# Two-layer encoder trunk with bidirectional gated recurrence and differential attention heads

A Trainium2 kernel in raw Bass, and a series of changes to it. Each change is traced through the code, then its result is given.

The kernel runs two layers of sixteen heads, eight gated-recurrence heads and eight attention heads, and each layer's projections are cut into weight units. SP loads the units into two `w_raw` buffers, ACT and DVE split each into a high and a low part in three `w_hi`/`w_lo` buffers, and PE multiplies them into two `proj` accumulators. ACT and DVE evacuate the results, the gate and rotary inputs going through the two slots of `stage`, and DVE turns those into `gate_f` and `gates` for the head's own computation. Each engine is a separate instruction stream. Semaphores with running counts, such as `lo_cut`, `unit_done`, `evacuated` and `stage_read`, order the writes and reads between and within the engines.

## The inputs

The reference program's inputs, by name, type and shape:

~~~text
x: float32 [1, 512, 1024]
meta_tokens: float32 [16, 1024]
norm_g: float32 [2, 1024]
w_in: float32 [2, 1024, 9216]
hg_lb_logits: float32 [2, 2, 1024]
hg_norm_g: float32 [2, 128]
diff_lambda: float32 [2, 4, 64]
diff_subln_g: float32 [2, 128]
w_out: float32 [2, 2048, 1024]
final_norm_g: float32 [1024]
~~~

## The kernel

This version passes the check below. Parts that the changes do not touch are left out, as marked.

~~~python
import math
from contextlib import ExitStack
import concourse.bass as bass
import numpy as np
from concourse import mybir
P = 128
DEPTH = 2
D_MODEL = 1024
N_META = 16
SEQ = 512
T = N_META + SEQ
HALF = T // 2
HG_HEADS = 8
AT_HEADS = 8
AT_HEAD_DIM = 64
HEADS = HG_HEADS + AT_HEADS
KT = D_MODEL // P
IN_TILES = 9216 // P
OUT_TILES = D_MODEL // P
NORM_EPS = 1e-6
F_FLOOR = 1e-30
ROPE_THETA = 10000.0
N_CHUNKS = SEQ // P
LEVELS = 8
META_LEVELS = 5
HG_TILES = ("zf", "zb", "q", "v", "g")
AT_TILES = ("aq", "ak", "av", "ag")
LAST = DEPTH - 1
SCALED = ("zf", "zb", "q", "v", "g", "av", "ag")
REAL_ONLY = ("q", "g", "aq", "ag", "outA", "outB", "outC")
STAGE_USE = {"zf": 0, "zb": 1, "g": 2, "aq": 0, "ak": 1, "ag": 2}
TOTALS_AT = {}
# ... lines 33 to 36 left out
TOTALS = _at
EARLY_TILES = 4
EARLY_K = KT - 1
def layer_units():
    units = []
    for c in range(HEADS):
        units += [(what, c, i, c - 1) for i, what in enumerate(HG_TILES if c < HG_HEADS else AT_TILES)]
        if c == HG_HEADS + 1:
            units += [("outA", c, j, c - 1) for j in range(OUT_TILES)]
# ... lines 46 to 49 left out
UNITS = layer_units()
LAYER_UNITS = len(UNITS)
FIRST_UNIT = {c: next(i for i, u in enumerate(UNITS) if u[1] == c and u[0] != "outA") for c in range(HEADS)}
OUT_A_END = max(i for i, u in enumerate(UNITS) if u[0] == "outA") + 1
OUT_B = UNITS.index(("outB", HEADS, 0, HEADS - 1))
OUT_LATE = OUT_B + EARLY_TILES
OUT_C = OUT_LATE + 2
TILE_ORDER = (EARLY_TILES, EARLY_TILES + 1, *range(EARLY_TILES), *range(EARLY_TILES + 2, OUT_TILES))
CUT_AFTER = {OUT_C: range(EARLY_TILES + 2), OUT_C + 1: (EARLY_TILES + 2,), OUT_C + 2: (EARLY_TILES + 3,)}
TURN_KEYS = LEVELS + 1
HG_STEPS = LEVELS + 5
KF, KB, QB, QF = range(4)
TURNS = LEVELS - 1
READY = LEVELS + 1
AT_STEPS = 2 * 6 + 1
HG_FEED = (2, 3, 3, 3, 3, 3, 4, 4, 3, 3, 3, 4, 2)
AT_FEED = (3, 3, 3, 2, 2, 3, 2, 3, 2, 3, 2, 2, 2)
LAST_FEED = (3, 3, 3, 3, 2, 2, 2, 2, 2, 2, 2, 1, 1)
STACK_AFTER = {FIRST_UNIT[c] + (12 if c == HG_HEADS + 1 else 6): c - HG_HEADS for c in range(HG_HEADS, HEADS)}
def steps_of(c):
    return HG_STEPS if c < HG_HEADS else AT_STEPS
def mix_step(c):
    return HG_STEPS - 2 if c < HG_HEADS else 2 if c == HG_HEADS else 3
def stack_steps(l, c):
    last = 2 * query_chunks(l) - 1
    return (LEVELS, TURN_KEYS + 1) if c < HG_HEADS else (last, last + 1)
def low_steps(l, c):
    last = 2 * query_chunks(l) - 1
    return (TURN_KEYS + 1, TURN_KEYS + 2) if c < HG_HEADS else (last + 1, last + 1)
def share_fed(c, s):
    shares = HG_FEED if c < HG_HEADS else AT_FEED if c < HEADS - 1 else LAST_FEED
    return sum(shares[:s + 1]) / sum(shares)
def fed_units(c):
    fed = [i for i, u in enumerate(UNITS) if u[3] == c]
    return fed[0], fed[-1] + 1
def pieces_per_unit(c):
    return EARLY_K if c == HEADS - 1 else KT
def fed_pieces(c):
# ... lines 88 to 95 left out
def pieces_by(c, s):
    if s < 0:
        return 0
    first, last = fed_units(c)
    pieces = (last - first) * pieces_per_unit(c)
    return round(share_fed(c, s) * pieces)
def units_after(c, s):
    earlier, now = pieces_by(c, s - 2), pieces_by(c, s - 1)
    last = {i: at for at, (i, _) in enumerate(fed_pieces(c))}
    return [i for i, at in last.items() if earlier <= at < now]
def unit_of(tile):
    return next(i for i, u in enumerate(UNITS) if u[0] == "outB" and u[2] == tile)
def short(l, what):
    return l == LAST and what in REAL_ONLY
def query_chunks(l):
    return N_CHUNKS + (l < LAST)
def before(a, full, per):
    return full * min(a, LAST * per) + (full - 1) * max(a - LAST * per, 0)
def turned(n):
    return before(n, 2, HEADS)
def gated_by(l, what, c):
    at = l * (3 * HG_HEADS + AT_HEADS)
    if what == "ag":
        return at + 3 * HG_HEADS + c - HG_HEADS + 1
    return at + 3 * c + STAGE_USE[what] + 1
def units_left(c):
    return units_after(c, steps_of(c)) if c >= 0 else ()
def landed():
    steps = {}
    for c in range(HEADS):
        for s in range(steps_of(c) + 1):
            for i in units_after(c, s):
                steps[i] = HG_STEPS * c + s
    return steps
LANDED = landed()
def raised():
    steps, taken = {}, set()
    for i, at in sorted(LANDED.items()):
        while at in taken:
            at += 1
        steps[i] = at
        taken.add(at)
    return steps
RAISED = raised()
def late_by(c, s, steps):
    return [i for i in LANDED if LANDED[i] + steps.get(UNITS[i][0], steps["any"]) == HG_STEPS * c + s]
def units_taken(c, s):
    return late_by(c, s, {"av": 0 if c == HG_HEADS else 1, "any": 0})
def units_gated(c, s):
    return [i for i in late_by(c, s, {"any": 1}) if UNITS[i][0] in ("zf", "zb", "g", "ag")]
def units_raised(c, s):
    return [i for i in RAISED if RAISED[i] == HG_STEPS * c + s]
def units_cut(c, s):
    return [i for i in RAISED if RAISED[i] + 1 == HG_STEPS * c + s]
def units_followed(c, s):
    wide = c == HG_HEADS
    return late_by(c, s, {"ak": 2 if wide else 1, "ag": 2 if wide else 3, "outA": 0, "outB": 0, "any": 2})
def split_turn(c, i):
    return c == HG_HEADS or c > HG_HEADS + 1 and UNITS[i][0] == "ak"
def turns_finished(c, s):
    return [i for i in units_followed(c, s - 1) if UNITS[i][0] in ("aq", "ak") and split_turn(c + 1, i)]
def encoder_trunk(nc, x_t, w_units, norm_g, lb_logits, hg_gain, lambdas, at_gain, final_g,
                  level_masks, identity, rope, out_t):
# ... lines 159 to 161 left out
    ALU = mybir.AluOpType
    ACT = mybir.ActivationFunctionType
    X = mybir.AxisListType.X
    N_RAW = 2
    N_CUT = 3
    ctx = ExitStack()
    with ctx:
        def sb(name, shape, dt=f32):
            return ctx.enter_context(nc.sbuf_tensor(name, shape, dt))
        def sem(name):
            return ctx.enter_context(nc.semaphore(name))
# ... lines 173 to 187 left out
        g_at = sb("g_at", [P, DEPTH])
        lb = sb("lb", [P, DEPTH, 2 * HG_HEADS])
        one_minus_lb = sb("one_minus_lb", [P, DEPTH, 2 * HG_HEADS])
        lb_work = sb("lb_work", [P, 4, 2 * HG_HEADS])
        lam_sum = sb("lam_sum", [P, DEPTH, 2])
        lam = sb("lam", [P, DEPTH])
        stage = sb("stage", [P, 2, 2, T])
        gate_f = sb("gate_f", [P, 3, T])
        totals = sb("totals", [P, 2, TOTALS])
# ... lines 197 to 202 left out
        q_level = sb("q_level", [P, 2, T])
        q_stack = sb("q_stack", [P, 2, T], f32r)
        k_stack = sb("k_stack", [P, 2, T], f32r)
        k_low = sb("k_low", [P, 2, T], f32r)
        gates = sb("gates", [P, 2, T])
        v_t = sb("v_t", [P, T])
        v_main = sb("v_main", [P, N_CHUNKS, P])
        v_meta = sb("v_meta", [P, P])
        cols = sb("cols", [P, 2 * N_CHUNKS, P])
        state_f = sb("state_f", [P, N_CHUNKS, P])
        state_b = sb("state_b", [P, N_CHUNKS, P])
        lam_in = state_f[:, :, :].rearrange("p a (b d) -> p a b d", b=2)
        lam_prod = state_b[:, 0:DEPTH, :].rearrange("p a (b d) -> p (a b) d", b=2)
        score = sb("score", [P, N_CHUNKS, P])
        score_meta = sb("score_meta", [P, P])
        o_rows = sb("o_rows", [P, N_CHUNKS + 1, P])
        o_sums = sb("o_sums", [P, N_CHUNKS + 1])
        o_inv = sb("o_inv", [P, N_CHUNKS + 1])
        minus_half = sb("minus_half", [P, N_CHUNKS + 1])
        mixed_t = sb("mixed_t", [P, T])
        sq = mixed_t
        rms_inv = sb("rms_inv", [P, T])
        eps_count = sb("eps_count", [P, 1])
        warm = sb("warm", [P, 1])
        neg_max = sb("neg_max", [P, 2, 2])
        row_sum = sb("row_sum", [P, 2, 2])
        row_inv = sb("row_inv", [P, 2, 2])
        proj = [ctx.enter_context(nc.psum_tensor(f"proj{i}", [P, 2, 512], f32)) for i in range(2)]
        pair = ctx.enter_context(nc.psum_tensor("pair", [P, 2, 512], f32))
        main = ctx.enter_context(nc.psum_tensor("main", [P, 512], f32))
        meta = ctx.enter_context(nc.psum_tensor("meta", [P, 512], f32))
        consts_in = sem("consts_in")
        masks_in = sem("masks_in")
        tables_in = sem("tables_in")
        x_in = [sem(f"x_in{k}") for k in range(KT)]
        gain_in = sem("gain_in")
        raw_in = [sem(f"raw_in{i}") for i in range(N_RAW)]
        out_stored = sem("out_stored")
        ones_set = sem("ones_set")
        pads_set = sem("pads_set")
        hi_cut = sem("hi_cut")
        lo_cut = sem("lo_cut")
        unit_done = sem("unit_done")
        evacuated = [sem(f"evacuated{i}") for i in range(2)]
        stage_read = sem("stage_read")
        qk_ready = sem("qk_ready")
        k_widened = sem("k_widened")
        k_copied = sem("k_copied")
        q_copied = sem("q_copied")
        level_done = sem("level_done")
        level_read = sem("level_read")
        meta_read = sem("meta_read")
        v_turned = sem("v_turned")
        v_ready = sem("v_ready")
        k_turned = sem("k_turned")
        k_ready = sem("k_ready")
        kv_done = sem("kv_done")
        states_ready = sem("states_ready")
        o_done = sem("o_done")
        sq_ready = sem("sq_ready")
        o_taken = sem("o_taken")
        o_inv_ready = sem("o_inv_ready")
        o_scaled = sem("o_scaled")
        o_turned = sem("o_turned")
# ... lines 267 to 282 left out
        u_hi_ready = sem("u_hi_ready")
        gated = sem("gated")
        tables_scaled = sem("tables_scaled")
        u_lo_ready = sem("u_lo_ready")
# ... lines 287 to 298 left out
        def tile_order(l):
            return TILE_ORDER if l > 0 else tuple(range(KT))
        def wait_tile(eng, n, k):
# ... lines 302 to 306 left out
            else:
                t = (n - 1) * LAYER_UNITS + (OUT_C if tile == EARLY_TILES - 1 else unit_of(tile))
                eng.wait_ge(evacuated[t % 2], evac_count(t))
        halves = (slice(0, HALF), slice(HALF, T))
        comps = (slice(0, AT_HEAD_DIM), slice(AT_HEAD_DIM, P))
        both = slice(0, HALF)
        def chunk(c):
            return slice(N_META + c * P, N_META + (c + 1) * P)
        def evac_count(t):
            return t // 2 + 1
        def last_out(l, j):
            return pair if j % 2 == 0 else proj[(l * LAYER_UNITS + OUT_C) % 2]
        def squares(j):
            return slice((j % N_CHUNKS) * P, (j % N_CHUNKS + 1) * P)
        def two(ap):
            return ap.rearrange("p (h n) -> p h n", h=2)
        def block_half(x, m, half):
            first = 0 if m < N_META else N_META
            return x[:, :, first:T].rearrange("p a (b h m) -> p a b h m", h=2, m=m)[:, :, :, half, :]
        def block_totals(a, m, half):
            n = (T if m <= N_META else SEQ) // m
            skip = 1 if m == N_META else 0
            src = gate_f[:, a, 0:T] if m == 1 else \
                totals[:, a, TOTALS_AT[m] + skip:TOTALS_AT[m] + n]
            return src.rearrange("p a (b h) -> p a b h", h=2)[:, :, :, half]
        def grown(l, what, bank):
            return bank[:, 0, 0:SEQ] if short(l, what) else bank[:, :, both]
        def rows_of(l, what, x):
            return x[:, N_META:T] if short(l, what) else two(x)
        def tokens(l, what):
            return slice(N_META if short(l, what) else 0, T)
        def normed(n):
            return slice(N_META if n == DEPTH else 0, T)
        def normed_halves(n):
            return ((0, slice(0, SEQ), normed(n)),) if n == DEPTH else \
                tuple((b, both, keys) for b, keys in enumerate(halves))
        def u_out(k):
            if k < 4:
                return decay[:, k, N_META:T]
            return ops[:, 0, k - 4, N_META:T]
        def halves_of(c, first, m, cols_at, n):
            at = ops[:, c % 2, first, cols_at:cols_at + n]
            return bass.AP(tensor=at.tensor, offset=at.offset,
                           ap=[[8 * T, P], [2 * m, n // (2 * m)], [T + m, 2], [1, m]])
        def moved_halves(c, first, m):
            at = 0 if m < N_META else N_META
            whole = halves_of(c, first, m, at, T - at)
            part, blocks, half, one = whole.ap
            return bass.AP(tensor=whole.tensor, offset=whole.offset, ap=[part, half, blocks, one])
        def facing_totals(m, first):
            at = gate_f[:, :, 0:T] if m == 1 else totals[:, :, TOTALS_AT[m]:TOTALS]
            skip = 1 if m == N_META else 0
            n_pairs = (T if m < N_META else SEQ) // (2 * m)
            across = at.ap[1][0]
            start, stride = (skip + 1, across - 1) if first == KF else (across + skip + 1, -across - 1)
            return bass.AP(tensor=at.tensor, offset=at.offset + start,
                           ap=[at.ap[0], [stride, 2], [2, n_pairs], [0, m]])
        block = ctx.enter_context(nc.Block())
        @block.sync
        def _(sp):
            def stack_other(a):
                sp.wait_ge(stack_lo, 4 * a + 2)
                for comp, rows in enumerate(comps):
                    sp.dma_start(q_stack[comps[1 - comp], comp, :].bitcast(f32), gate_f[rows, 2, :])\
                        .then_inc(stacked, 16)
                sp.wait_ge(stack_hi, 4 * (a + 1))
                for comp, rows in enumerate(comps):
                    sp.dma_start(k_stack[comps[1 - comp], comp, :].bitcast(f32),
                                 k_stack[rows, comp, :].bitcast(f32)).then_inc(stacked, 16)
            sp.dma_start(g_in[:, :, :], norm_g).then_inc(gain_in, 16)
            sp.dma_start(h[:, 0, :], x_t[:, 0, :]).then_inc(x_in[0], 16)
            for u in range(DEPTH * LAYER_UNITS):
                if u == 1:
                    for k in range(1, KT):
                        sp.dma_start(h[:, k, :], x_t[:, k, :]).then_inc(x_in[k], 16)
                if u == N_RAW:
                    for dst, src in ((ident[:, :], identity), (lb[:, :, :], lb_logits), (g_hg[:, :], hg_gain),
                                     (g_at[:, :], at_gain), (g_final[:, :], final_g),
                                     (lam_in[:, :, :, :], lambdas)):
                        sp.dma_start(dst, src).then_inc(consts_in, 16)
                if u == N_RAW + 1:
                    sp.dma_start(masks[:, :, :], level_masks).then_inc(masks_in, 16)
                    sp.dma_start(cos_sin[:, :, :], rope).then_inc(tables_in, 16)
                if u == LAYER_UNITS:
                    sp.wait_ge(stage_read, 3 * HEADS)
                    sp.dma_start(cos_sin[:, :, :], rope).then_inc(tables_in, 16)
                if u >= N_RAW:
                    sp.wait_ge(lo_cut, u - N_RAW + 1)
                sp.dma_start(w_raw[:, u % N_RAW, :, :], w_units[u]).then_inc(raw_in[u % N_RAW], 16)
                if u % LAYER_UNITS in STACK_AFTER:
                    stack_other(u // LAYER_UNITS * AT_HEADS + STACK_AFTER[u % LAYER_UNITS])
            for k in range(KT):
                sp.wait_ge(out_ready, k + 1)
                sp.dma_start(out_t[k], u_out(k)).then_inc(out_stored, 16)
            sp.wait_ge(out_stored, 16 * KT)
        @block.gpsimd
        def _(pool):
            pool.memset(ones[:, :], 1.0).then_inc(ones_set, 1)
            pool.memset(eps_count[:, :], D_MODEL * NORM_EPS).then_inc(ones_set, 1)
            pool.memset(o_sums[:, :], 0.0).then_inc(ones_set, 1)
            pool.memset(minus_half[:, :], -0.5).then_inc(ones_set, 1)
            pool.memset(v_meta[:, :], 0.0).then_inc(pads_set, 1)
            pool.memset(score_meta[:, :], 0.0).then_inc(pads_set, 1)
            pool.memset(cols[:, 7, :], 0.0).then_inc(pads_set, 1)
            pool.memset(o_rows[:, N_CHUNKS, :], 0.0).then_inc(pads_set, 1)
            pool.memset(k_low[:, :, :].bitcast(f32), 0.0).then_inc(pads_set, 1)
            def invert_rms(n):
                pool.wait_ge(sq_ready, n + 1)
# ... lines 415 to 421 left out
            def cut_mixed(n):
                pool.wait_ge(mix_hi_ready, n + 1)
                ts = tokens(n // HEADS, "outA")
                pool.tensor_tensor(mix_lo[:, n % 8, ts], mixed_t[:, ts],
                                   mix_hi[:, n % 8, ts].bitcast(f32), ALU.subtract)\
                    .then_inc(mix_lo_ready, 1)
# ... lines 428 to 435 left out
        def _(act):
            own = [0]
            first_squares = [0]
            def step(ins):
                own[0] += 1
                ins.then_inc(act_step, 1)
                return own[0]
            def cut_high(u):
                act.wait_ge(raw_in[u % N_RAW], 16 * (u // N_RAW + 1))
                if u >= N_CUT:
                    act.wait_ge(unit_done, u - N_CUT + 1)
                act.activation(w_hi[:, u % N_CUT, :, :], w_raw[:, u % N_RAW, :, :], ACT.Copy)\
                    .then_inc(hi_cut, 1)
            def square_h(n, k):
                wait_tile(act, n, k)
                if k >= 4:
                    act.wait_ge(h_sq_added, n * (KT - 2) + max(k - 4, 1))
                act.activation(decay[:, k % 4, normed(n)], h[:, tile_order(n)[k], normed(n)], ACT.Square)\
                    .then_inc(h_sq, 1)
            def cut_u_high(l, k):
# ... lines 456 to 460 left out
                wait_tile(act, l, k)
                act.activation(u_hi[:, tile, :], h[:, tile, :], ACT.Copy, scale=g_in[:, l, tile:tile + 1])\
                    .then_inc(u_hi_ready, 1)
            def root(n):
                act.wait_ge(h_sq_summed, n + 1)
                if n == DEPTH:
                    act.activation(rms_inv[:, normed(n)], pair[:, 0, 0:SEQ], ACT.Sqrt, bias=eps_count[:, :])\
                        .then_inc(root_ready, 1)
                else:
                    act.activation(two(rms_inv[:, :]), pair[:, :, both], ACT.Sqrt, bias=eps_count[:, :])\
                        .then_inc(root_ready, 1)
            def load_root_table():
                step(act.activation(warm[:, :], eps_count[:, :], ACT.Sqrt))
            def raise_next(t):
                if t + N_CUT < DEPTH * LAYER_UNITS:
                    cut_high(t + N_CUT)
            def evacuate(l, i):
                what, c, j, _ = UNITS[i]
                t = l * LAYER_UNITS + i
                if what in ("aq", "ak"):
                    use = (l * HEADS + c) * 3 + STAGE_USE[what]
                    act.wait_ge(unit_done, t + 1)
                    if use >= 2:
                        act.wait_ge(stage_read, use - 1)
                    act.activation(rows_of(l, what, stage[:, use % 2, 0, :]), grown(l, what, proj[t % 2]), ACT.Copy,
                                   scale=AT_HEAD_DIM ** -0.5 if what == "aq" else 1.0)\
                        .then_inc(evacuated[t % 2], 1)
            def gate(l, i):
                what, c, _, _ = UNITS[i]
                t = l * LAYER_UNITS + i
                use = (l * HEADS + c) * 3 + STAGE_USE[what]
                a, b = (stage[:, use % 2, x, tokens(l, what)] for x in range(2))
                if what in ("zf", "zb"):
                    d = 0 if what == "zf" else 1
                    row = d * HG_HEADS + c
                    act.wait_ge(evacuated[t % 2], evac_count(t))
                    w = step(act.activation(b, a, ACT.Sigmoid, scale=-1.0))
                    act.activation(a, a, ACT.Sigmoid).then_inc(gated, 1)
                    if t == 0:
                        act.wait_ge(bounds_ready, 1)
                    act.wait_ge(act_step, w)
                    act.activation(ops[:, c % 2, (KF, KB)[d], :], b, ACT.Copy,
                                   scale=one_minus_lb[:, l, row:row + 1]).then_inc(k_scaled, 1)
                elif what in ("g", "ag"):
                    act.wait_ge(evacuated[t % 2], evac_count(t))
                    if what == "g":
                        act.activation(a, b, ACT.Sigmoid).then_inc(gated, 1)
                    else:
                        act.activation(a, b, ACT.Tanh, scale=0.5).then_inc(gated, 1)
            def copy_v(n):
                act.wait_ge(v_turned, n + 1)
                step(act.activation(v_main[:, :, :], main[:, :].rearrange("p (c n) -> p c n", c=4), ACT.Copy))
                act.activation(v_meta[0:N_META, :], meta[0:N_META, 0:P], ACT.Copy).then_inc(v_ready, 1)
            def scale_output(n):
                act.wait_ge(o_inv_ready, n + 1)
                chunks = query_chunks(n // HEADS)
                for j in range(chunks):
                    rows = P if j < N_CHUNKS else N_META
                    ins = act.activation(o_rows[0:rows, j, :], o_rows[0:rows, j, :], ACT.Copy,
                                         scale=o_inv[0:rows, j:j + 1])
                    if j < chunks - 1:
                        step(ins)
                    else:
                        ins.then_inc(o_scaled, 1)
            def copy_diagonal(g):
                act.wait_ge(level_done, g * LEVELS + 1)
                act.activation(score[:, :, :], pair[:, 0, :].rearrange("p (c n) -> p c n", c=N_CHUNKS),
                               ACT.Copy).then_inc(level_read, 1)
# ... lines 529 to 539 left out
            def copy_queries(g, c, lv):
                act.wait_ge(qk_ready, g * READY + lv + 1)
                if lv > 2:
                    act.wait_ge(level_done, g * LEVELS + lv - 1)
                m = 2 ** (lv - 1)
                first = 0 if m < N_META else N_META
                dst = q_level[:, lv % 2, first:T].rearrange("p (b h m) -> p b h m", h=2, m=m)
                act.activation(dst, halves_of(c, QB, m, first, T - first), ACT.Copy).then_inc(q_copied, 1)
# ... lines 548 to 598 left out
            def attend(l, c, s):
                n, a = l * HEADS + c, l * AT_HEADS + c - HG_HEADS
                i, comp = s // 2, s % 2
                chunks, chunks_before = query_chunks(l), before(a, 5, AT_HEADS)
                if comp == 1 and i == chunks - 1:
                    copy_turned(a, i - 1, chunks_before)
                if i < chunks:
# ... lines 606 to 609 left out
                    act.activation(two(decay[0:rows, 2 * (i % 2) + comp, :]), pair[0:rows, :, both],
                                   ACT.Exp, bias=neg_max[0:rows, i % 2, comp:comp + 1],
                                   accum_out=row_sum[0:rows, i % 2, comp:comp + 1]).then_inc(exp_done, 1)
                if s == 1:
                    copy_v(n)
                if comp == 0 and 2 <= i < 2 + chunks:
# ... lines 616 to 621 left out
                    inv = row_inv[0:rows, j % 2, 0:1]
                    act.activation(o_rows[0:rows, j, :], meta[0:rows, 0:P], ACT.Copy, scale=inv)\
                        .then_inc(pv_read if j < chunks - 1 else o_taken, 1)
                    if j < chunks - 1:
                        act.wait_ge(pv_read, before(a, 4, AT_HEADS) + j + 1)
                    else:
                        act.wait_ge(o_taken, n + 1)
# ... lines 629 to 638 left out
            def stack_high(l, c, i):
                act.wait_ge(stage_read, 3 * (l * HEADS + c) + i + 1)
                for comp, rows in enumerate(comps):
                    act.activation((q_stack, k_stack)[i][rows, comp, :], gate_f[rows, i, :], ACT.Copy)\
                        .then_inc(stack_hi, 1)
            def round_mixed(l, c):
                n = l * HEADS + c
                if c >= HG_HEADS:
                    act.wait_ge(unit_done, l * LAYER_UNITS + OUT_A_END)
                act.wait_ge(mixed, n + 1)
                ts = tokens(l, "outA")
                act.activation(mix_hi[:, c % 8, ts], mixed_t[:, ts], ACT.Copy).then_inc(mix_hi_ready, 1)
# ... lines 651 to 703 left out
        def _(dve):
            own = [0]
            def step(ins):
                own[0] += 1
                ins.then_inc(dve_step, 1)
                return own[0]
            def after(w):
                dve.wait_ge(dve_step, w)
            made = {}
# ... lines 713 to 724 left out
            def prepare_lower_bounds():
# ... lines 726 to 742 left out
                for l in range(DEPTH):
                    init = 0.8 - 0.6 * math.exp(-0.3 * l)
                    w = step(dve.tensor_tensor(lam[:, l:l + 1], lam_sum[:, l, 0:1], lam_sum[:, l, 1:2],
                                               ALU.subtract))
                    after(w)
                    step(dve.tensor_scalar(lam[:, l:l + 1], lam[:, l:l + 1], -1.0, -init, ALU.mult, ALU.add))
                    step(dve.tensor_scalar(g_at[:, l:l + 1], g_at[:, l:l + 1],
                                           math.sqrt(P) * (1.0 - init) * 0.5, None, ALU.mult))
                step(dve.tensor_scalar(g_hg[:, :], g_hg[:, :], math.sqrt(P), None, ALU.mult))
                w = step(dve.tensor_scalar(g_final[:, :], g_final[:, :], math.sqrt(D_MODEL), None, ALU.mult))
                after(w)
            def cut_low(u):
                dve.wait_ge(hi_cut, u + 1)
                dve.tensor_tensor(w_lo[:, u % N_CUT, :, :], w_raw[:, u % N_RAW, :, :],
                                  w_hi[:, u % N_CUT, :, :].bitcast(f32), ALU.subtract).then_inc(lo_cut, 1)
            def cut_after(l, units):
                for i in units:
                    if l * LAYER_UNITS + i + N_CUT < DEPTH * LAYER_UNITS:
                        cut_low(l * LAYER_UNITS + i + N_CUT)
            def add_squares(n, k):
                dve.wait_ge(h_sq, n * KT + k + 1)
                if k > 1:
                    dve.wait_ge(h_sq_added, n * (KT - 2) + k - 1)
                ts = normed(n)
                dve.tensor_tensor(sq[:, ts], decay[:, 0, ts] if k == 1 else sq[:, ts], decay[:, k % 4, ts],
                                  ALU.add).then_inc(h_sq_added, 1)
            def invert_roots(n):
                dve.wait_ge(root_ready, n + 1)
                after(step(dve.reciprocal(rms_inv[:, normed(n)], rms_inv[:, normed(n)])))
            def cut_u_low(l, k):
                tile = tile_order(l)[k]
                wait_tile(dve, l, k)
                dve.wait_ge(u_hi_ready, l * KT + k + 1)
                dve.scalar_tensor_tensor(u_lo[:, tile, :], h[:, tile, :], g_in[:, l, tile:tile + 1],
                                         u_hi[:, tile, :].bitcast(f32), ALU.mult, ALU.subtract)\
                    .then_inc(u_lo_ready, 1)
            def scale_tables(l):
                dve.wait_ge(tables_in, 16 * (l + 1))
                dve.tensor_tensor(cos_sin[:, :, :], cos_sin[:, :, :],
                                  rms_inv[:, :].unsqueeze(1).to_broadcast([P, 2, T]), ALU.mult)\
                    .then_inc(tables_scaled, 1)
                dve.wait_ge(tables_scaled, l + 1)
            def evacuate(l, i):
                what, c, _, _ = UNITS[i]
                if what not in SCALED:
                    return
                t = l * LAYER_UNITS + i
                g = l * HG_HEADS + c
                dve.wait_ge(unit_done, t + 1)
                use = (l * HEADS + c) * 3 + STAGE_USE.get(what, 0)
                if what in ("zf", "zb", "g", "ag") and use >= 2:
                    dve.wait_ge(stage_read, use - 1)
                if what in ("zf", "zb", "g"):
                    if 2 * g + (what == "g") > 0:
                        dve.wait_ge(k_scaled, 2 * g + (what == "g"))
                    dst = stage[:, use % 2, 1 if what == "g" else 0, :]
                elif what == "ag":
                    dst = stage[:, use % 2, 1, :]
                elif what == "q":
                    if g > 0:
# ... lines 803 to 809 left out
                dve.tensor_tensor(rows_of(l, what, dst), grown(l, what, proj[t % 2]), rows_of(l, what, rms_inv),
                                  ALU.mult).then_inc(evacuated[t % 2], 1)
            def norm_out():
                invert_roots(DEPTH)
                for k in range(KT):
                    dve.scalar_tensor_tensor(u_out(k), h[:, k, N_META:T], g_final[:, k:k + 1],
                                             rms_inv[:, N_META:T], ALU.mult, ALU.mult).then_inc(out_ready, 1)
            def follow(l, i):
                what, c, j, _ = UNITS[i]
                t = l * LAYER_UNITS + i
                n = l * HEADS + c
                if what in ("outA", "outB"):
                    dve.wait_ge(unit_done, t + 1)
                    sums = rows_of(l, what, h[:, j, :])
                    dve.tensor_tensor(sums, sums, grown(l, what, proj[t % 2]), ALU.add)\
                        .then_inc(evacuated[t % 2], 1)
                    return
                if what in ("q", "v", "av"):
                    return
                if what == "outC":
                    for tile in range(EARLY_TILES):
                        first = l * LAYER_UNITS + unit_of(tile)
                        dve.wait_ge(evacuated[first % 2], evac_count(first))
                        if tile < EARLY_TILES - 1:
                            dve.wait_ge(last_done, l * (EARLY_TILES - 1) + tile + 1)
# ... lines 835 to 837 left out
                        dve.tensor_tensor(sums, sums, grown(l, what, last_out(l, tile)), ALU.add)\
                            .then_inc(last_added if tile < EARLY_TILES - 1 else evacuated[t % 2], 1)
                        add_squares(l + 1, TILE_ORDER.index(tile) - 1)
                    return
                use = n * 3 + STAGE_USE[what]
                if what in ("aq", "ak"):
                    dve.wait_ge(evacuated[t % 2], evac_count(t))
                else:
                    dve.wait_ge(gated, gated_by(l, what, c))
                if use:
                    dve.wait_ge(stage_read, use)
                ts = tokens(l, what)
                a, b = stage[:, use % 2, 0, ts], stage[:, use % 2, 1, ts]
                if what in ("zf", "zb"):
                    d = 0 if what == "zf" else 1
                    row = d * HG_HEADS + c
                    oml = one_minus_lb[:, l, row:row + 1]
                    w = step(dve.tensor_scalar(a, a, oml, lb[:, l, row:row + 1], ALU.mult, ALU.add))
                    after(w)
                    dve.tensor_scalar(gate_f[:, d, :], a, F_FLOOR, None, ALU.max)\
                        .then_inc(stage_read, 1)
                elif what == "g":
                    dve.tensor_tensor(gates[:, c % 2, ts], a, b, ALU.mult).then_inc(stage_read, 1)
                elif what == "ag":
                    dve.scalar_tensor_tensor(gates[:, c % 2, ts], a, 1.0, b, ALU.add, ALU.mult)\
                        .then_inc(stage_read, 1)
                else:
                    made["swapped"] = step(dve.stream_shuffle(b, a, [r ^ 1 for r in range(32)]))
                    after(made["swapped"])
                    step(dve.tensor_tensor(a, a, cos_sin[:, 0, ts], ALU.mult))
                    if not split_turn(c, i):
                        finish_turn(l, i)
            def finish_turn(l, i):
                what, c, _, _ = UNITS[i]
                use = (l * HEADS + c) * 3 + STAGE_USE[what]
                ts = tokens(l, what)
                a, b = stage[:, use % 2, 0, ts], stage[:, use % 2, 1, ts]
                after(made["swapped"])
                w = step(dve.tensor_tensor(b, b, cos_sin[:, 1, ts], ALU.mult))
                after(w)
                if c > HG_HEADS:
                    dve.wait_ge(stack_lo, 4 * (l * AT_HEADS + c - HG_HEADS))
                dve.tensor_tensor(gate_f[:, 0 if what == "aq" else 1, ts], a, b, ALU.add).then_inc(stage_read, 1)
            def stack_low(a, i):
                for comp, rows in enumerate(comps):
                    dve.wait_ge(stack_hi, 4 * a + 2 * i + comp + 1)
                    low = gate_f[rows, 2, :] if i == 0 else k_low[rows, comp, :]
                    dve.tensor_tensor(low, gate_f[rows, i, :],
                                      (q_stack, k_stack)[i][rows, comp, :].bitcast(f32),
                                      ALU.subtract).then_inc(stack_lo, 1)
            def copy_level(g, lv):
                dve.wait_ge(level_done, g * LEVELS + lv + 1)
                src = pair[:, lv % 2, :].rearrange("p (c n) -> p c n", c=N_CHUNKS)
                dve.wait_ge(level_read, g * LEVELS + lv)
                if g == 0:
                    dve.wait_ge(masks_in, 16)
                mask = masks[:, lv - 1, :].unsqueeze(1).to_broadcast([P, N_CHUNKS, P])
                dve.copy_predicated(score[:, :, :], mask, src).then_inc(level_read, 1)
            def copy_meta_levels(g):
                dve.wait_ge(level_done, g * LEVELS + META_LEVELS)
                w = step(dve.tensor_copy(score_meta[0:N_META, 0:N_META], meta[0:N_META, 0:N_META]))
                for lv in range(1, META_LEVELS):
                    after(w)
                    ins = dve.copy_predicated(score_meta[0:N_META, 0:N_META], masks[0:N_META, lv - 1, 0:N_META],
                                              meta[0:N_META, lv * N_META:(lv + 1) * N_META])
# ... lines 903 to 906 left out
            def total_pairs(lv):
                m = 2 ** (lv - 1)
                first = 0 if m < N_META else N_META
                n_pairs = (T - first) // (2 * m)
                out_at = TOTALS_AT[2 * m]
                if lv > 1:
                    after(made["totals"])
                made["totals"] = step(dve.tensor_tensor(
                    totals[:, :, out_at:out_at + n_pairs],
                    block_totals(slice(0, 2), m, 0), block_totals(slice(0, 2), m, 1), ALU.mult))
            def start_operands(l, c):
# ... lines 918 to 921 left out
                t = l * LAYER_UNITS + FIRST_UNIT[c] + 2
                dve.wait_ge(evacuated[t % 2], evac_count(t))
                dve.wait_ge(stage_read, 3 * (l * HEADS + c) + 2)
                step(dve.tensor_tensor(ops[:, c % 2, QB, :], q_raw, gate_f[:, 1, :], ALU.mult))
                dve.tensor_tensor(ops[:, c % 2, QF, :], q_raw, gate_f[:, 0, :], ALU.mult)\
                    .then_inc(qk_ready, 1)
            def widen_keys(g, c, lv):
                m = 2 ** (lv - 1)
                dve.wait_ge(k_copied, g * TURNS + lv)
                if lv > 1:
                    dve.wait_ge(k_widened, g * TURNS + lv - 1)
                    after(made["totals"])
                else:
                    dve.wait_ge(qk_ready, g * READY + 1)
                keys = moved_halves(c, KF, m)
                dve.tensor_tensor(keys, keys, facing_totals(m, KF), ALU.mult).then_inc(k_widened, 1)
            def widen_queries(g, c, lv):
                m = 2 ** (lv - 1)
                dve.wait_ge(qk_ready, g * READY + lv + 1)
                dve.wait_ge(q_copied, g * TURNS + lv)
                queries = moved_halves(c, QB, m)
                dve.tensor_tensor(queries, queries, facing_totals(m, QB), ALU.mult).then_inc(qk_ready, 1)
            def chain_back(g):
# ... lines 945 to 949 left out
                for j in (2, 1, 0):
                    after(w)
                    w = step(dve.scalar_tensor_tensor(state_b[:, j, :], state_b[:, j + 1, :],
                                                      totals[:, 1, at + j:at + j + 1],
                                                      pair[:, 0, j * P:(j + 1) * P], ALU.mult, ALU.add))
            def chain_forward(g):
# ... lines 956 to 958 left out
                for j in range(3):
                    after(w)
                    ins = dve.scalar_tensor_tensor(state_f[:, j + 1, :], state_f[:, j, :],
                                                   totals[:, 0, at + j:at + j + 1],
# ... lines 963 to 990 left out
            def gate_meta(l, c):
                if l == LAST:
                    return
                gain = g_hg[:, l:l + 1] if c < HG_HEADS else g_at[:, l:l + 1]
                dve.wait_ge(o_turned, turned(l * HEADS + c) + 2)
                dve.scalar_tensor_tensor(mixed_t[:, 0:N_META], meta[:, 0:N_META], gain,
                                         gates[:, c % 2, 0:N_META], ALU.mult, ALU.mult).then_inc(mixed, 1)
# ... lines 998 to 1026 left out
            def row_max(a, i, comp):
                rows = P if i < 4 else N_META
                dve.wait_ge(s_done, 2 * before(a, 5, AT_HEADS) + 2 * i + comp + 1)
                dve.tensor_reduce(neg_max[0:rows, i % 2, comp:comp + 1], pair[0:rows, :, both],
                                  axis=mybir.AxisListType.XY, op=ALU.max, negate=True)\
                    .then_inc(max_ready, 1)
# ... lines 1033 to 1123 left out
        def _(pe):
            def piece(l, i, k):
                what, c, j, _ = UNITS[i]
                t = l * LAYER_UNITS + i
                if k == 0:
                    pe.wait_ge(lo_cut, t + 1)
                    if t >= 2:
                        pe.wait_ge(evacuated[t % 2], evac_count(t - 2))
                    if what == "outA":
                        pe.wait_ge(mix_lo_ready, l * HEADS + HG_HEADS)
# ... lines 1134 to 1149 left out
            def last_piece(l, tile):
# ... lines 1151 to 1153 left out
                elif tile == 1:
                    pe.wait_ge(evacuated[t % 2], evac_count(t - 2))
                else:
                    pe.wait_ge(last_added, l * (EARLY_TILES - 1) + tile - 1)
# ... lines 1158 to 1164 left out
            def feed(l, c, s):
                for i, k in fed_pieces(c)[pieces_by(c, s - 1):pieces_by(c, s)]:
                    piece(l, i, k)
# ... lines 1168 to 1178 left out
            def turn_v(l, c):
                if l == 0 and c == 0:
                    pe.wait_ge(consts_in, 16 * 6)
                t = l * LAYER_UNITS + FIRST_UNIT[c] + (3 if c < HG_HEADS else 2)
                pe.wait_ge(evacuated[t % 2], evac_count(t))
                if l * HEADS + c > 0:
                    pe.wait_ge(o_taken, l * HEADS + c)
# ... lines 1186 to 1196 left out
                def operands(at, n):
                    if lv == 0:
                        return k_sum[:, at:at + n], q_raw[:, at:at + n]
                    return k_level[:, lv % 2, at:at + n], q_level[:, lv % 2, at:at + n]
# ... lines 1201 to 1207 left out
            def turn_main(n):
                pe.wait_ge(o_scaled, n + 1)
                for j in range(N_CHUNKS):
                    ins = pe.transpose(main[:, j * P:(j + 1) * P], o_rows[:, j, :], ident[:, :])
                ins.then_inc(o_turned, 1)
            def turn_meta(n):
                if n // HEADS == LAST:
                    return
                pe.transpose(meta[:, 0:P], o_rows[:, N_CHUNKS, :], ident[:, :])\
                    .then_inc(o_turned, 1)
# ... lines 1218 to 1278 left out
            def attend(l, c, s):
# ... lines 1280 to 1312 left out
                if comp == 1 and 1 <= i < 1 + chunks:
# ... lines 1314 to 1317 left out
                    else:
                        pe.wait_ge(pv_read, before(a, 4, AT_HEADS) + j)
                    pe.wait_ge(p_ready, chunks_before + j + 1)
                    p = qk_dec[0:rows, j % 2, 0, :]
# ... lines 1322 to 1390 left out
def kernel(x, meta_tokens, norm_g, w_in, hg_lb_logits, hg_norm_g, diff_lambda, diff_subln_g,
# ... lines 1392 to 1415 left out
    args = [nc.dram_tensor(k, v.shape, mybir.dt.from_np(v.dtype), kind="ExternalInput").ap()
            for k, v in arrays.items()]
    out = nc.dram_tensor("out_t", (KT, P, SEQ), mybir.dt.float32, kind="ExternalOutput").ap()
# ... lines 1419 to 1422 left out
~~~

## The check

Each version is built for the chip and then run in the instruction-level simulator with its race detector on. The run must end, and the outputs must be finite and agree with the reference within bounds. A version can fail by a data race (a PSUM bank conflict among them), a semaphore race, a deadlock, NaN or inf, wrong values, a read of memory that it has not written, or a refusal by the build. The simulator fills memory that was never written with NaN and refuses most reads of bytes that still belong to an earlier tile.

## Change 1, to the kernel above

~~~diff
--- before.py
+++ after.py
@@ -66,6 +66,10 @@
 AT_FEED = (3, 3, 3, 2, 2, 3, 2, 3, 2, 3, 2, 2, 2)
 LAST_FEED = (3, 3, 3, 3, 2, 2, 2, 2, 2, 2, 2, 1, 1)
 STACK_AFTER = {FIRST_UNIT[c] + (12 if c == HG_HEADS + 1 else 6): c - HG_HEADS for c in range(HG_HEADS, HEADS)}
+SWAP_AFTER = {i + 4: i for i, u in enumerate(UNITS) if u[0] in ("aq", "ak")}
+def swaps_by(t):
+    l, i = divmod(t, LAYER_UNITS)
+    return (l + 1) * sum(x <= i for x in SWAP_AFTER.values()) + l * sum(x > i for x in SWAP_AFTER.values())
 def steps_of(c):
     return HG_STEPS if c < HG_HEADS else AT_STEPS
 def mix_step(c):
@@ -245,6 +249,7 @@
         unit_done = sem("unit_done")
         evacuated = [sem(f"evacuated{i}") for i in range(2)]
         stage_read = sem("stage_read")
+        swapped = sem("swapped")
         qk_ready = sem("qk_ready")
         k_widened = sem("k_widened")
         k_copied = sem("k_copied")
@@ -373,6 +378,14 @@
                 for comp, rows in enumerate(comps):
                     sp.dma_start(k_stack[comps[1 - comp], comp, :].bitcast(f32),
                                  k_stack[rows, comp, :].bitcast(f32)).then_inc(stacked, 16)
+            def swap_rows(l, i):
+                what, c, _, _ = UNITS[i]
+                t = l * LAYER_UNITS + i
+                use = (l * HEADS + c) * 3 + STAGE_USE[what]
+                a, b = (stage[:, use % 2, x, tokens(l, what)] for x in range(2))
+                sp.wait_ge(evacuated[t % 2], evac_count(t))
+                for row in range(2):
+                    sp.dma_start(b[row:P:2, :], a[1 - row:P:2, :]).then_inc(swapped, 16)
             sp.dma_start(g_in[:, :, :], norm_g).then_inc(gain_in, 16)
             sp.dma_start(h[:, 0, :], x_t[:, 0, :]).then_inc(x_in[0], 16)
             for u in range(DEPTH * LAYER_UNITS):
@@ -393,6 +406,8 @@
                 if u >= N_RAW:
                     sp.wait_ge(lo_cut, u - N_RAW + 1)
                 sp.dma_start(w_raw[:, u % N_RAW, :, :], w_units[u]).then_inc(raw_in[u % N_RAW], 16)
+                if u % LAYER_UNITS in SWAP_AFTER:
+                    swap_rows(u // LAYER_UNITS, SWAP_AFTER[u % LAYER_UNITS])
                 if u % LAYER_UNITS in STACK_AFTER:
                     stack_other(u // LAYER_UNITS * AT_HEADS + STACK_AFTER[u % LAYER_UNITS])
             for k in range(KT):
@@ -862,8 +877,7 @@
                     dve.scalar_tensor_tensor(gates[:, c % 2, ts], a, 1.0, b, ALU.add, ALU.mult)\
                         .then_inc(stage_read, 1)
                 else:
-                    made["swapped"] = step(dve.stream_shuffle(b, a, [r ^ 1 for r in range(32)]))
-                    after(made["swapped"])
+                    dve.wait_ge(swapped, 16 * 2 * swaps_by(t))
                     step(dve.tensor_tensor(a, a, cos_sin[:, 0, ts], ALU.mult))
                     if not split_turn(c, i):
                         finish_turn(l, i)
@@ -872,7 +886,6 @@
                 use = (l * HEADS + c) * 3 + STAGE_USE[what]
                 ts = tokens(l, what)
                 a, b = stage[:, use % 2, 0, ts], stage[:, use % 2, 1, ts]
-                after(made["swapped"])
                 w = step(dve.tensor_tensor(b, b, cos_sin[:, 1, ts], ALU.mult))
                 after(w)
                 if c > HG_HEADS:
~~~

The change replaces the `stream_shuffle` of each `aq` and `ak` unit with two row-swapping DMAs that SP issues in `swap_rows`, counted on one semaphore, `swapped`. Two things are to be checked: whether `swapped` reaches `16 * 2 * swaps_by(t)` only when both DMAs of that unit have landed, and whether SP's wait on `evacuated` inside the weight-load loop is always met by work that needs no later load.

Each `aq` or `ak` unit adds two DMAs of 16 to `swapped`, so 32 per unit. For `aq` of head 9 in layer 0, `swaps_by(t)` is 3 and DVE waits for 96. The pair for `ak` of the same head raises the same counter. ACT evacuates that `ak` (use 28) once `stage_read` is 27, which covers heads 0 to 8 and no read of head 9. SP's load ahead of the pair needs the low cut of the unit three after `aq`. `units_cut` places that cut one step after `RAISED[i]`, while `units_followed` places `aq` two steps after landing.

Both pairs can therefore be in flight while DVE waits for 96. The Trainium skill's DMA page states that a DMA's engines finish independently and each adds its own count. Increments from `ak`'s pair can thus stand in for missing ones of `aq`.

At the second place, unit `t` needs `pe.wait_ge(lo_cut, t + 1)`, whose load went out four loads earlier, so SP's wait can be met. The count at 96 does not prove `aq`'s rows of `b` landed.

Verdict: it fails with a semaphore race.

Result: the version failed with a semaphore race.

~~~text
SemaphoreRace: DVE (I-5385) waits for semaphore $123 swapped >= 96, which can be met by SP (I-178) (incremented it to 80), SP (I-179) (incremented it to 96) and also by SP (I-183) (incremented it to 112), SP (I-184) (incremented it to 128): on hardware the wait may pass after either.
~~~

## Change 2, to the kernel above

~~~diff
--- before.py
+++ after.py
@@ -66,6 +66,7 @@
 AT_FEED = (3, 3, 3, 2, 2, 3, 2, 3, 2, 3, 2, 2, 2)
 LAST_FEED = (3, 3, 3, 3, 2, 2, 2, 2, 2, 2, 2, 1, 1)
 STACK_AFTER = {FIRST_UNIT[c] + (12 if c == HG_HEADS + 1 else 6): c - HG_HEADS for c in range(HG_HEADS, HEADS)}
+SWAP_AFTER = {i + 4: i for i, u in enumerate(UNITS) if u[0] in ("aq", "ak")}
 def steps_of(c):
     return HG_STEPS if c < HG_HEADS else AT_STEPS
 def mix_step(c):
@@ -245,6 +246,7 @@
         unit_done = sem("unit_done")
         evacuated = [sem(f"evacuated{i}") for i in range(2)]
         stage_read = sem("stage_read")
+        swapped = {what: sem(f"swapped_{what}") for what in ("aq", "ak")}
         qk_ready = sem("qk_ready")
         k_widened = sem("k_widened")
         k_copied = sem("k_copied")
@@ -373,6 +375,14 @@
                 for comp, rows in enumerate(comps):
                     sp.dma_start(k_stack[comps[1 - comp], comp, :].bitcast(f32),
                                  k_stack[rows, comp, :].bitcast(f32)).then_inc(stacked, 16)
+            def swap_rows(l, i):
+                what, c, _, _ = UNITS[i]
+                t = l * LAYER_UNITS + i
+                use = (l * HEADS + c) * 3 + STAGE_USE[what]
+                a, b = (stage[:, use % 2, x, tokens(l, what)] for x in range(2))
+                sp.wait_ge(evacuated[t % 2], evac_count(t))
+                for row in range(2):
+                    sp.dma_start(b[row:P:2, :], a[1 - row:P:2, :]).then_inc(swapped[what], 16)
             sp.dma_start(g_in[:, :, :], norm_g).then_inc(gain_in, 16)
             sp.dma_start(h[:, 0, :], x_t[:, 0, :]).then_inc(x_in[0], 16)
             for u in range(DEPTH * LAYER_UNITS):
@@ -393,6 +403,8 @@
                 if u >= N_RAW:
                     sp.wait_ge(lo_cut, u - N_RAW + 1)
                 sp.dma_start(w_raw[:, u % N_RAW, :, :], w_units[u]).then_inc(raw_in[u % N_RAW], 16)
+                if u % LAYER_UNITS in SWAP_AFTER:
+                    swap_rows(u // LAYER_UNITS, SWAP_AFTER[u % LAYER_UNITS])
                 if u % LAYER_UNITS in STACK_AFTER:
                     stack_other(u // LAYER_UNITS * AT_HEADS + STACK_AFTER[u % LAYER_UNITS])
             for k in range(KT):
@@ -872,7 +884,6 @@
                 use = (l * HEADS + c) * 3 + STAGE_USE[what]
                 ts = tokens(l, what)
                 a, b = stage[:, use % 2, 0, ts], stage[:, use % 2, 1, ts]
-                after(made["swapped"])
                 w = step(dve.tensor_tensor(b, b, cos_sin[:, 1, ts], ALU.mult))
                 after(w)
                 if c > HG_HEADS:
~~~

The change has SP issue two row-swapping DMAs per `aq` and `ak` unit through `swap_rows`, and drops `after(made["swapped"])` from `finish_turn`. Two things are to be checked: whether `finish_turn` reads `b` only after the `stream_shuffle` that writes it has completed, and whether the DMAs' reads of `a` and writes of `b` in `stage` are ordered against every DVE access of those bytes.

`follow` still issues `made["swapped"] = step(dve.stream_shuffle(b, a, [r ^ 1 for r in range(32)]))` and then `after(made["swapped"])`. `finish_turn` is issued behind that wait on the same DVE queue, whether called at once or later. Its read of `b` therefore still follows the completed shuffle, and the dropped wait was a repeat.

The first `aq` is unit 40, head 8 of layer 0, with use 24, so `b` is `stage[:, 0, 1, ...]`. SP's `swap_rows` waits for `evacuated[0]` at 21 and then writes the even and the odd rows of `b`. DVE waits for the same `evacuated[0]` at 21, and for `stage_read` at 24, and then its shuffle writes all rows of `b`. The DMAs raise `swapped["aq"]`, but DVE goes on after `dve_step` alone.

The two writers of `b` are thus unordered. The harm goes past equal values written twice: DVE multiplies `a` by the cosine in place while a DMA may still read it, and a late DMA can overwrite the `b` that `finish_turn` has scaled by the sine.

Verdict: it fails with a data race.

Result: the version failed with a data race.

~~~text
RaceCondition: Single-core race (core 0)
WRITE(stage) without proper synchronization with prior op WRITE(stage) that updates swapped_aq to 16, but this WRITE only waited on swapped_aq >= 0. The prior op is SDMA packets on HWDGE queue of SP (qSPDynamicHW) engines 0,1,2,3,4,5,6,7,8,9,10,11,12,13,14,15 (#62 on engine 0).
Prior Instruction I-158 :  SP DMACopy wait:S[evacuated0]>=21 out=[dt.float32@stage_set+528:[[4224, 64], [1, 528]]] in=[dt.float32@stage_set+2112:[[4224, 64], [1, 528]]] queue=qSPDynamicHW mode=Copy oob_is_err=True cce_op=AluOpType.bypass single_packet=False ant_dge_precooked=False  update:S[swapped_aq]+=16
[cut]
~~~

## Change 3, to the kernel above

~~~diff
--- before.py
+++ after.py
@@ -494,11 +494,13 @@
                     d = 0 if what == "zf" else 1
                     row = d * HG_HEADS + c
                     act.wait_ge(evacuated[t % 2], evac_count(t))
-                    w = step(act.activation(b, a, ACT.Sigmoid, scale=-1.0))
-                    act.activation(a, a, ACT.Sigmoid).then_inc(gated, 1)
+                    step(act.activation(b, a, ACT.Sigmoid, scale=-1.0))
+                    w = step(act.activation(a, a, ACT.Sigmoid))
                     if t == 0:
                         act.wait_ge(bounds_ready, 1)
                     act.wait_ge(act_step, w)
+                    act.activation(a, a, ACT.Identity, scale=one_minus_lb[:, l, row:row + 1],
+                                   bias=lb[:, l, row:row + 1]).then_inc(gated, 1)
                     act.activation(ops[:, c % 2, (KF, KB)[d], :], b, ACT.Copy,
                                    scale=one_minus_lb[:, l, row:row + 1]).then_inc(k_scaled, 1)
                 elif what in ("g", "ag"):
~~~

The change adds to `gate` an in-place `Identity` activation on `a` with scale `one_minus_lb` and bias `lb`, and moves the `gated` increment onto it. Two things are to be checked: whether `act_step` and `bounds_ready` order the new activation after the writes of all its operands, and whether the value `follow` stores in `gate_f` has the lower-bound scale and offset applied exactly once.

For `zf` and `zb`, `w` is now the step count of the second `Sigmoid`, the one that writes `a`. `act.wait_ge(act_step, w)` asks for both sigmoids' increments, so `a` and `b` are complete before `Identity` and the later `Copy` read them. The wait on `bounds_ready` at `t == 0` stands ahead of the first `Identity`, and ACT's queue is strict FIFO. `gated` still rises once per unit, now when `Identity` completes.

`Identity` leaves lb + oml·s in `a`, where s is the sigmoid, `lb` is the bias and `one_minus_lb` is the scale. DVE's `follow` waits for `gated` and still runs `w = step(dve.tensor_scalar(a, a, oml, lb[:, l, row:row + 1], ALU.mult, ALU.add))`, with the same row of the same two tables. The value floored into `gate_f` is lb + oml·(lb + oml·s).

With a bound of 0.25 and s of 0.5, the intended gate is 0.625 and the stored one is 0.71875. `total_pairs` multiplies these gates together over blocks, so the error compounds through the decays of the recurrence and reaches the output.

Verdict: it gives wrong values.

Result: the version gave wrong values.

~~~text
output 0 (1, 512, 1024): relative error 2.929e-01 (under 2e-2 is asked for); farthest at (0, 336, 493): 1.839341163635254 for -3.2690584659576416
~~~
